# A change to a kernel

A Trainium2 kernel in Tile. Each change is traced through the code before it is run; then its result is given, and at the end why.

## The inputs

From the reference program:

~~~python
D_MODEL = 1024
BATCH = 1
SEQ = 1024
DEPTH = 1
CHUNK = 64
SUB = 16
N_SUB = CHUNK // SUB
EPS = 1e-6
A_HEADS = 8
A_DK = 128
A_KEY = A_HEADS * A_DK
A_DV = D_MODEL // A_HEADS
B_HEADS = 4
B_KEY = D_MODEL // 2
B_DK = B_KEY // B_HEADS
B_DV = D_MODEL // B_HEADS
B_RANK = 16
B_GATE_NORM = 16.0
C_HEADS = 8
C_DK = 128
C_KEY = C_HEADS * C_DK
C_DV = D_MODEL // C_HEADS
C_CONV = 4
C_QKV = 2 * C_KEY + D_MODEL
D_FF = 4 * D_MODEL
N_BRANCH = 3
SPLITS = (A_KEY, A_KEY, D_MODEL, D_MODEL,
          B_KEY, B_KEY, D_MODEL, B_RANK, D_MODEL,
          C_QKV, C_HEADS, C_HEADS, D_MODEL,
          N_BRANCH * D_MODEL)
N_IN = 2 * A_KEY + 2 * D_MODEL + 2 * B_KEY + 2 * D_MODEL + B_RANK + C_QKV + 2 * C_HEADS + D_MODEL + N_BRANCH * D_MODEL
kernel_name = 'hybrid_hgrn2_gla_gdn_encoder'
_first_inputs = setup_inputs
_narrow_inputs = setup_inputs
~~~

The reference program's inputs, by name, type and shape:

~~~text
x: float32 [1, 1024, 1024]
ln_mix_pre: float32 [1, 1024]
ln_mix_post: float32 [1, 1024]
ln_mlp_pre: float32 [1, 1024]
ln_mlp_post: float32 [1, 1024]
w_in: float32 [1, 1024, 14368]
hgrn_lb_logits: float32 [1, 1024]
gla_w_gk: float32 [1, 16, 512]
gla_b_gk: float32 [1, 512]
gdn_conv: float32 [1, 4, 3072]
gdn_a_log: float32 [1, 8]
gdn_dt_bias: float32 [1, 8]
hgrn_onorm: float32 [1, 128]
gla_onorm: float32 [1, 256]
gdn_onorm: float32 [1, 128]
w_out: float32 [1, 1024, 1024]
w_up: float32 [1, 1024, 4096]
w_down: float32 [1, 4096, 1024]
~~~

## The kernel

This version passes the check below. Parts that the changes do not touch are left out, as marked.

~~~python
from contextlib import ExitStack
import numpy as np
import concourse.bass as bass
import concourse.tile as tile
from concourse import mybir
from concourse._compat import with_exitstack
F32 = mybir.dt.float32
F32R = mybir.dt.float32r
I32 = mybir.dt.int32
AF = mybir.ActivationFunctionType
ALU = mybir.AluOpType
AX = mybir.AxisListType
PSUM = bass.MemoryType.PSUM
DRAM = bass.MemoryType.DRAM
P = 128
T = 1024
D = 1024
NK = 8
EPS = 1e-6
DK = 128
SLOT = 528
BIG = 1040
NEG = -1e30
LEVELS = (0, 1, 2, 4, 8, 16)
WTILES, UTILES, UIN, BIN, DEPTH, PLAIN = 26, 10, 5, 4, 5, 3
OFF = {}
# ... lines 27 to 32 left out
def _cols(name, start, n):
    return (OFF[name] + start, n)
# ... lines 35 to 51 left out
def layout(inputs):
    f = {k: np.asarray(v) for k, v in inputs.items()}
    w, up = f["w_in"][0], f["w_up"][0]
    def tiled(m):
        k, n = m.shape
        return np.ascontiguousarray(m.reshape(k // P, P, n).transpose(1, 0, 2))
    def take(segs):
        return tiled(np.concatenate([w[:, s:s + n] for s, n in segs], axis=1))
    def percol(v):
        return np.ascontiguousarray(v.reshape(-1, P).T)
    def rows(v):
        return np.ascontiguousarray(np.broadcast_to(v.reshape(1, -1), (P, v.size)))
    i = np.arange(P)
    masks = np.zeros((P, 6, 64), np.float32)
    masks[:, 0] = i[:, None] == 2 * np.arange(64)[None]
    masks[:, 1] = i[:, None] // 2 == np.arange(64)[None]
    for n, h in enumerate(LEVELS[2:]):
        blk = np.arange(64)[None] // h
        masks[:, 2 + n] = (i[:, None] // (2 * h) == blk) & (i[:, None] % (2 * h) < h)
    consts = np.zeros((P, 5, P), np.float32)
    consts[:, 4, :64] = i[:, None] % 64 == np.arange(64)[None]
# ... lines 73 to 76 left out
    return {
# ... lines 78 to 92 left out
        "dtb": rows(f["gdn_dt_bias"][0]),
        "masks": masks,
        "consts": consts,
    }
class Pipe:
    def __init__(self, ctx, tc, a, out):
        self.tc, self.nc, self.a, self.out = tc, tc.nc, a, out
        pool = lambda name, bufs=1, **k: ctx.enter_context(tc.tile_pool(name=name, bufs=bufs, **k))
        self.const = pool("const")
        self.hold = ExitStack()
        ctx.enter_context(tc.tile_pool(name="edge", bufs=1, side="right")).tile([P, 8], F32, name="edge")
        self.hp = self.hold.enter_context(tc.tile_pool(name="h", bufs=1, side="right"))
        self.dram = pool("scratch", space=DRAM)
        self.psum = ctx.enter_context(ExitStack())
        self.banks = ExitStack()
        self.pj = self.banks.enter_context(tc.tile_pool(name="pj", bufs=5, space=PSUM))
        self.mx = self.banks.enter_context(tc.tile_pool(name="mx", bufs=3, space=PSUM))
# ... lines 110 to 112 left out
    def name(self, s):
        self.n += 1
        return f"{s}_{self.n}"
    def scratch(self, s, shape):
        return self.dram.tile(list(shape), F32, name=self.name(s))
    def bank(self, s="mx"):
        return self.mx.tile([P, 512], F32, name=self.name(s), tag="mx")
    def pbank(self):
        return self.pj.tile([P, 512], F32, name=self.name("pj"), tag="pj")
    def m(self, s):
        return self.mp.tile([P, SLOT], F32, name=self.name(s), tag="m")
    def c(self, s):
        return self.cp.tile([P, 512], F32, name=self.name(s), tag="c")
    def e(self, s):
        return self.ep.tile([P, 512], F32, name=self.name(s), tag="e")
    def big(self, s, dt=F32, n=1024):
        return self.wp.tile([P, BIG], dt, name=self.name(s), tag="w")[:, :n]
    def w4(self, s, dt=F32):
        return self.big(s, dt)
    def tiny(self, s, n):
        return self.tp.tile([P, 64], F32, name=self.name(s), tag="tiny")[:, :n]
    def split(self, raw, hi, lo):
        return self.nc.scalar.copy(hi, raw), self.nc.vector.tensor_tensor(lo, raw, hi, ALU.subtract)
    def load_w(self, src, nk, width, late=None):
        with self.tc.high_priority(offset=self.ahead):
            return self._load_w(src, nk, width, late)
    def _load_w(self, src, nk, width, late):
        per = 1024 // width
        out = []
        for c in range(0, nk, per):
# ... lines 143 to 146 left out
            hi, lo = (pool.tile([P, BIG], F32R, name=self.name(n), tag="w")[:, :m * width] for n in ("whi", "wlo"))
# ... lines 148 to 151 left out
    def product(self, bank, stat, mov, close=True, opened=False, more=False):
        n = len(stat)
        def mm(x, y, first, last):
            self.nc.tensor.matmul(bank, x, y, start=first and not (opened or more), stop=last and close, skip_group_check=more)
        for k in range(n):
            (sh, sl), (mh, ml) = stat[k], mov[k]
            mm(sh, mh, k == 0, False)
            mm(sh, ml, False, False)
            mm(sl, mh, False, k == n - 1)
    def rsqrt(self, x, n):
        v = self.nc.vector
        y, t = self.tiny("rs_y", n), self.tiny("rs_t", n)
        v.tensor_scalar(y.bitcast(I32), x.bitcast(I32), 1, None, ALU.logical_shift_right)
        v.tensor_scalar(y.bitcast(I32), y.bitcast(I32), -1.0, float(0x5F3759DF), ALU.mult, ALU.add)
        v.tensor_scalar(x, x, -0.5, None, ALU.mult)
        for i in range(3):
            v.tensor_tensor(t, y, y, ALU.mult)
            v.tensor_tensor(t, t, x, ALU.mult)
            v.scalar_tensor_tensor(x if i == 2 else y, t, 1.5, y, ALU.add, ALU.mult)
    def soon(self):
        return self.tc.high_priority(offset=self.evac)
    def rstd(self, ms, eps):
        v = self.nc.vector
        y, t, h = self.tiny("rq_y", 1), self.tiny("rq_t", 1), self.tiny("rq_h", 1)
        self.nc.scalar.activation(y, ms, AF.Sqrt, bias=eps)
        v.tensor_scalar(h, ms, eps, -0.5, ALU.add, ALU.mult)
        v.reciprocal(y, y)
        v.tensor_tensor(t, y, y, ALU.mult)
        v.tensor_tensor(t, t, h, ALU.mult)
        v.scalar_tensor_tensor(h, t, 1.5, y, ALU.add, ALU.mult)
        return h
def load_consts(p):
    nc, c, a = p.nc, p.const, p.a
    cs = c.tile([P, 5, P], F32, name="cs")
    nc.sync.dma_start(cs, a["consts"])
    p.ident, p.tri, p.neg, p.ones = (cs[:, i, :] for i in range(4))
    p.fold = cs[:, 4, 0:64]
    p.lnpre = c.tile([P, 8], F32, name="lnpre")
    nc.sync.dma_start(p.lnpre, a["lnpre"])
def load_more(p):
    nc, c, a = p.nc, p.const, p.a
    mk = c.tile([P, 6, 64], F32, name="mk")
    nc.sync.dma_start(mk, a["masks"])
    p.masks = mk.bitcast(I32)
    for n, w in (("onorm", 512), ("lbl", 8), ("bgk", 4), ("alog", 8), ("dtb", 8)):
        t = c.tile([P, w], F32, name=n)
        nc.sync.dma_start(t, a[n])
        setattr(p, n, t)
    p.conv = c.tile([P, 24, 4], F32, name="conv")
    nc.sync.dma_start(p.conv, a["conv"])
    nc.vector.tensor_scalar(p.onorm, p.onorm, 0.5, None, ALU.mult)
def lower_bound(p):
    nc, v = p.nc, p.nc.vector
    mx, e, lb, om = (p.const.tile([P, 8], F32, name=n) for n in ("lb_mx", "lb_e", "lb", "lb_om"))
    v.tensor_copy(mx, p.lbl)
    v.tensor_tensor(e, p.lbl, mx, ALU.subtract)
    nc.scalar.activation(e, e, AF.Exp)
    v.reciprocal(mx, e)
    v.tensor_tensor(e, e, mx, ALU.mult)
    v.tensor_tensor(lb, e, e, ALU.subtract)
    v.tensor_scalar(lb, lb, 0.0, 1.0, ALU.max, ALU.min)
    v.tensor_scalar(om, lb, -1.0, 1.0, ALU.mult, ALU.add)
    p.lb, p.om = lb, om
def stage_in(p):
    nc, v = p.nc, p.nc.vector
    hi = p.hp.tile([P, NK, T], F32R, name="hT_hi", tag="hi")
    lo = p.hp.tile([P, NK, T], F32R, name="hT_lo", tag="lo")
    p.h = (hi, lo)
    def front(t):
        xs = []
        for j in range(2):
            xt = p.stage.tile([P, D], F32, name=p.name("x_in"), tag="x_in", bufs=4)
# ... lines 224 to 229 left out
        for xt in xs:
            junk, ms = p.stage.tile([P, D], F32, name=p.name("junk"), tag="junk"), p.tiny("ms_x", 1)
# ... lines 232 to 235 left out
    def back(t, xs):
        dst = slice(t * P, (t + 2) * P)
        for k0 in range(0, NK, 2):
            b = p.bank("xT")
            for i in range(2):
                for j in range(2):
                    o = (2 * i + j) * P
                    nc.tensor.transpose(b[:, o:o + P], xs[j][:, (k0 + i) * P:(k0 + i + 1) * P], p.ident)
            for i in range(2):
                k, s = k0 + i, b[:, 2 * i * P:2 * (i + 1) * P]
                nc.scalar.activation(hi[:, k, dst], s, AF.Identity, scale=p.lnpre[:, k:k + 1])
                v.scalar_tensor_tensor(lo[:, k, dst], s, p.lnpre[:, k:k + 1], hi[:, k, dst], ALU.mult, ALU.subtract)
    xs = front(0)
    yield
# ... lines 250 to 254 left out
def h_moving(p, half):
    s = slice(half * 512, half * 512 + 512)
    return [(p.h[0][:, k, s], p.h[1][:, k, s]) for k in range(NK)]
def h_stationary(p, t):
    s = slice(t * P, (t + 1) * P)
    return [(p.h[0][:, k, s], p.h[1][:, k, s]) for k in range(NK)]
def channel(w, j):
    return [(hi[:, j * P:(j + 1) * P], lo[:, j * P:(j + 1) * P]) for hi, lo in w]
def bc(ap, shape):
    return ap.broadcast_to(list(shape))
def small_part(p):
    nc, v, act = p.nc, p.nc.vector, p.nc.scalar
    wgk = p.m("wgk")[0:16, :512]
    nc.sync.dma_start(wgk, p.a["wgk"])
    sm = []
    for half in range(2):
        b = p.bank("smT")
        for c in range(4):
            nc.tensor.transpose(b[0:16, c * P:(c + 1) * P], p.narrow[:, half * 4 + c, 0:16], p.ident)
        s = p.m("sm")[0:16, :512]
        act.copy(s, b[0:16, :])
        sm.append(s)
    cab = p.narrow[:, :, 16:32].rearrange("p c (s h) -> p c s h", s=2)
    p.beta = p.const.tile([P, 64], F32, name="beta")
    act.activation(p.beta.rearrange("p (h c) -> p h c", h=8), cab[:, :, 1, :].rearrange("p c h -> p h c"), AF.Sigmoid)
    fb = []
    def decay_exp(heads):
        for hd in heads:
            for half in range(2):
                b = p.bank("fb")
                nc.tensor.matmul(b, wgk[:, hd * P:(hd + 1) * P], sm[half], start=True, stop=True)
                x, t = p.e("fbx"), p.m("fbt")[:, :512]
                act.activation(x, b, AF.Identity, bias=p.bgk[:, hd:hd + 1])
                act.activation(t, x, AF.Abs)
                act.activation(t, t, AF.Exp, scale=-1.0)
                fb.append((hd, half, x, t))
    def decay_log():
        for _, _, x, t in fb:
            act.activation(t, t, AF.Ln, bias=1.0)
            v.scalar_tensor_tensor(x, x, 0.0, t, ALU.min, ALU.subtract)
    def decay_end():
        for hd, half, x, t in fb:
            act.activation(x, x, AF.Exp, scale=1.0 / 16.0)
            p.fbd[hd, half] = p.scratch("fb", [P, 512])
            nc.scalar.dma_start(p.fbd[hd, half], x)
        fb.clear()
    p.dtd, p.fbd = {}, {}
    la = p.tiny("la", 64)
    u, t1 = p.tiny("sp_u", 64), p.tiny("sp_t", 64)
    ea = p.tiny("ea", 8)
    act.activation(ea, p.alog, AF.Exp)
    u3 = u.rearrange("p (h c) -> p h c", h=8)
    v.tensor_tensor(u3, cab[:, :, 0, :].rearrange("p c h -> p h c"), bc(p.dtb.unsqueeze(2), [P, 8, 8]), ALU.add)
    act.activation(t1, u, AF.Abs)
    act.activation(t1, t1, AF.Exp, scale=-1.0)
    decay_exp(range(4))
    act.activation(t1, t1, AF.Ln, bias=1.0)
    v.scalar_tensor_tensor(u, u, 0.0, t1, ALU.max, ALU.add)
    v.tensor_scalar(ea, ea, -1.0, None, ALU.mult)
    v.tensor_tensor(la.rearrange("p (h c) -> p h c", h=8), u3, bc(ea.unsqueeze(2), [P, 8, 8]), ALU.mult)
    decay_log()
    b = p.bank("cum")
    nc.tensor.matmul(b[:, 0:64], p.tri, la, start=True, stop=True)
    nc.tensor.matmul(b[:, 64:128], p.ones, la, start=True, stop=True)
    nc.tensor.matmul(b[0:64, 128:256], la, p.tri, start=True, stop=True)
    keep = lambda n, s=64: p.const.tile([P, s], F32, name=n)
    p.bcol, p.alast, p.ebcol, p.ekd = keep("bcol"), keep("alast"), keep("ebcol"), keep("ekd")
    v.tensor_copy(p.bcol, b[:, 0:64])
    v.tensor_tensor(p.ekd, b[:, 64:128], p.bcol, ALU.subtract)
    act.activation(p.ekd, p.ekd, AF.Exp)
    act.activation(p.alast, b[:, 64:128], AF.Exp)
    act.activation(p.ebcol, p.bcol, AF.Exp)
    br = p.m("brow")
    v.tensor_copy(br[0:64, 0:128], b[0:64, 128:256])
    act.activation(br[0:64, 128:256], br[0:64, 0:128], AF.Exp)
    p.brow, p.ebrow = p.scratch("brow", [64, P]), p.scratch("ebrow", [64, P])
    nc.sync.dma_start(p.brow, br[0:64, 0:128])
    nc.sync.dma_start(p.ebrow, br[0:64, 128:256])
    decay_end()
    yield
    for h in range(8):
        for half in range(2):
            bb = p.e("browb").rearrange("p (c i) -> p c i", c=4)
            r0 = h * 8 + half * 4
            nc.sync.dma_start(bb, p.brow[r0:r0 + 4, :].partition_broadcast(P))
            for c in range(4):
                v.scalar_tensor_tensor(bb[:, c, :], bb[:, c, :], p.bcol[:, r0 + c:r0 + c + 1], p.neg,
                                       ALU.subtract, ALU.add)
            act.activation(bb, bb, AF.Exp)
            d = p.scratch("dt", [P, 4, P])
            nc.scalar.dma_start(d, bb)
            p.dtd[h, half] = d
        if h % 2:
            yield
def conv_silu(p, project, ct, s):
    nc, v, act = p.nc, p.nc.vector, p.nc.scalar
    pad, acc = p.big("pad", n=BIG), p.big(s)
    v.memset(pad[:, 0:3], 0.0)
    for half in range(2):
        b, t = project(half), slice(half * 512, half * 512 + 512)
        with p.soon():
            act.copy(pad[:, 3 + half * 512:515 + half * 512], b)
            act.activation(acc[:, t], b, AF.Identity, scale=p.conv[:, ct, 3:4])
    for j in range(3):
        v.scalar_tensor_tensor(acc, pad[:, j:j + T], p.conv[:, ct, j:j + 1], acc, ALU.mult, ALU.add)
    act.activation(acc, acc, AF.Silu)
    return acc
def projected(p, w):
    def run(half):
        b = p.pbank()
        p.product(b, w, h_moving(p, half))
        return b
    return run
def keys_part(p, w, pair):
    nc, v = p.nc, p.nc.vector
    for j in range(2):
        h = 2 * pair + j
        full = conv_silu(p, projected(p, channel(w, j)), 8 + h, "ks")
        for half in range(2):
            ks = full[:, half * 512:half * 512 + 512]
            d = p.scratch("ks", [P, 512])
            nc.scalar.dma_start(d, ks)
            p.ksd[h, half] = d
            kb = p.bank("kk")
            for c in range(4):
                kc = ks[:, c * P:(c + 1) * P]
                nc.tensor.matmul(kb[:, c * P:(c + 1) * P], kc, kc, start=True, stop=True)
            dt = p.m("dt_in")[:, :512]
            nc.sync.dma_start(dt.rearrange("p (c i) -> p c i", c=4), p.dtd[h, half])
            nt = p.m("nt")[:, :512]
            v.tensor_tensor(nt, kb, dt, ALU.mult)
            n4 = nt.rearrange("p (c s i) -> p c s i", c=4, s=2)
            for a in range(2):
                r0 = a * 64 + h * 8 + half * 4
                nc.sync.dma_start(p.dgd[r0:r0 + 4].rearrange("c j i -> j c i"), n4[a * 64:a * 64 + 64, :, a, :])
            p.ntd[h, half] = p.scratch("nt", [64, 4, 64])
            nc.sync.dma_start(p.ntd[h, half], n4[0:64, :, 1, :])
def solve_part(p):
    nc, v = p.nc, p.nc.vector
    keep = lambda n, s=64: p.const.tile([P, s], F32, name=n)
    def turn(x, dst):
        w = p.m("turn")[:, :P]
        v.memset(w, 0.0)
        for a in (0, 64):
            v.tensor_copy(w[a:a + 64, a:a + 64], x[a:a + 64, :])
        b = p.bank("turn")
        nc.tensor.matmul(b[:, 0:64], w, p.fold, start=True, stop=True)
        v.tensor_copy(dst, b[:, 0:64])
    p.early.close()
    yp = p.early.enter_context(p.tc.tile_pool(name="solve", bufs=1, reuse_waits="tile"))
    sv = yp.tile([P, 64, 64], F32, name="sv", tag="y16")
    for i in range(4):
        nc.sync.dma_start(sv[:, 16 * i:16 * i + 16, :], p.dgd[:, 16 * i:16 * i + 16, :])
    diag = sv.rearrange("p j i -> p (j i)")[:, 0:4096:65]
    rows, brows = p.tiny("rows", 64), p.tiny("brows", 64)
    turn(p.beta, brows)
    v.tensor_scalar(rows, diag, EPS, None, ALU.add)
    p.rsqrt(rows, 64)
    v.scalar_tensor_tensor(brows, brows, -1.0, rows, ALU.mult, ALU.mult)
    turn(rows, p.rk)
    p.nrb, p.skbe, p.skd = keep("nrb"), keep("skbe"), keep("skd")
    v.scalar_tensor_tensor(p.nrb, p.rk, -1.0, p.beta, ALU.mult, ALU.mult)
    v.tensor_tensor(p.skbe, p.nrb, p.ebcol, ALU.mult)
    v.tensor_tensor(p.skd, p.rk, p.ekd, ALU.mult)
    yield
    v.tensor_tensor(sv, sv, bc(brows.unsqueeze(1), [P, 64, 64]), ALU.mult)
    yield
    v.tensor_tensor(sv, sv, bc(rows.unsqueeze(2), [P, 64, 64]), ALU.mult)
    v.memset(diag, 1.0)
    yield
    for j in range(1, 63):
        n = 63 - j
        lim = 512 // n
        for c0 in range(0, j, lim):
            m = min(lim, j - c0)
            t3 = yp.tile([P, 512], F32, name=p.name("sv_t"), tag="sv_t", bufs=2)[:, :m * n].rearrange("p (c i) -> p c i", c=m)
            v.tensor_tensor(t3, bc(sv[:, j, j + 1:64].unsqueeze(1), [P, m, n]),
                            bc(sv[:, c0:c0 + m, j:j + 1], [P, m, n]), ALU.mult)
            v.tensor_tensor(sv[:, c0:c0 + m, j + 1:64], sv[:, c0:c0 + m, j + 1:64], t3, ALU.add)
        yield
    p.zsd = p.scratch("zs", [P, 64, 64])
    nc.sync.dma_start(p.zsd, sv)
    p.xsd = p.scratch("xs", [64, 64, 64])
    for i0 in range(0, 64, 8):
        xt = p.m("xt")[0:64, :512].rearrange("p (i j) -> p i j", i=8)
        v.tensor_copy(xt, sv[0:64].rearrange("p j i -> p i j")[:, i0:i0 + 8, :])
        nc.sync.dma_start(p.xsd[:, i0:i0 + 8, :], xt)
    yield
def blocks(t, h):
    return t.rearrange("p (n two h) -> p n two h", two=2, h=h)
def linear_attention(p, q, qx, k, f, v_at, dv, o_out, ss_out):
    nc, v, act, mm = p.nc, p.nc.vector, p.nc.scalar, p.nc.tensor.matmul
    at = p.big("at")
    st = None
    nc.gpsimd.memset(at, 0.0)
    at3 = at.rearrange("p (c i) -> p c i", c=8)
    k3 = k.rearrange("p (c i) -> p c i", c=8)
    q3 = q.rearrange("p (c i) -> p c i", c=8)
    def put(lev, h, data, c=slice(0, 8)):
        dst = at.rearrange("p (c n two h) -> p c n two h", c=8, two=2, h=h)
        dst = dst[:, c, :, 0 if lev == 0 else 1, :]
        n = 64 // h
        mask = bc(p.masks[:, lev, :].rearrange("p (n h) -> p n h", h=h).unsqueeze(1), [P, c.stop - c.start, n, h])
        v.copy_predicated(dst, mask, data.rearrange("p c (n h) -> p c n h", h=h))
    def update(h):
        fb, qb, kb = blocks(f, h), blocks(q, h), blocks(k, h)
        n = 512 // h
        first, second = fb[:, :, 0, h - 1:h], fb[:, :, 1, h - 1:h]
        v.tensor_tensor(qb[:, :, 1, :], qb[:, :, 1, :], bc(first, [P, n, h]), ALU.mult)
        v.tensor_tensor(kb[:, :, 0, :], kb[:, :, 0, :], bc(second, [P, n, h]), ALU.mult)
        v.tensor_tensor(second, second, first, ALU.mult)
    b = p.bank("E").rearrange("p (c i) -> p c i", c=8)
    for c in range(8):
        mm(b[:, c, 0:64], k3[:, c, :], q3[:, c, 0:128:2], start=True, stop=True)
    put(0, 1, b[:, :, 0:64])
    f2, q2, k2 = blocks(f, 1), blocks(q, 1), blocks(k, 1)
    fe, fo = f2[:, :, 0, 0], f2[:, :, 1, 0]
    v.tensor_tensor(k2[:, :, 0, 0], k2[:, :, 0, 0], fo, ALU.mult)
    v.tensor_tensor(q2[:, :, 0, 0], q2[:, :, 0, 0], fe, ALU.mult)
    qx0 = qx.rearrange("p (c s i) -> p c s i", c=8, s=2)
    fo4 = f.rearrange("p (c i two) -> p c i two", c=8, two=2)[:, :, :, 1]
    qo4 = q.rearrange("p (c i two) -> p c i two", c=8, two=2)[:, :, :, 1]
    v.tensor_tensor(qo4, qx0[:, :, 0, :], fo4, ALU.mult)
    v.tensor_tensor(q2[:, :, 1, 0], q2[:, :, 1, 0], fe, ALU.mult)
    v.tensor_tensor(fo, fo, fe, ALU.mult)
    v.tensor_copy(qx0[:, :, 1, :].rearrange("p c (n h) -> p c n h", h=2),
             q.rearrange("p (c n two h) -> p c n two h", c=8, two=2, h=2)[:, :, :, 1, :])
    for c0 in (0, 4):
        b = p.bank("L12").rearrange("p (c i) -> p c i", c=4)
        for j in range(4):
            c = c0 + j
            mm(b[:, j, :], k3[:, c, :], qx[:, c * P:(c + 1) * P], start=True, stop=True)
        put(1, 1, b[:, :, 0:64], slice(c0, c0 + 4))
        put(2, 2, b[:, :, 64:128], slice(c0, c0 + 4))
    update(2)
    for lev, h in ((3, 4), (4, 8), (5, 16)):
        b = p.bank("L").rearrange("p (c i) -> p c i", c=8)
        qb = q.rearrange("p (c n two h) -> p c n two h", c=8, two=2, h=h)
        for c in range(8):
            mm(b[:, c, 0:64], k3[:, c, :], qb[:, c, :, 1, :], start=True, stop=True)
        put(lev, h, b[:, :, 0:64])
        update(h)
    b = p.bank("L32").rearrange("p (c i) -> p c i", c=8)
    for c in range(8):
        for s in (0, 64):
            mm(b[s:s + 32, c, 0:32], k3[:, c, s:s + 32], q3[:, c, s + 32:s + 64], start=True, stop=True)
    for s in (0, 64):
        act.copy(at3[s:s + 32, :, s + 32:s + 64], b[s:s + 32, :, 0:32])
    update(32)
    b = p.bank("L64").rearrange("p (c i) -> p c i", c=8)
    for c in range(8):
        mm(b[0:64, c, 0:64], k3[:, c, 0:64], q3[:, c, 64:128], start=True, stop=True)
    act.copy(at3[0:64, :, 64:128], b[0:64, :, 0:64])
    update(64)
    kt = []
    for c0 in (0, 4):
        b = p.bank("kT")
        for j in range(4):
            nc.tensor.transpose(b[:, j * P:(j + 1) * P], k3[:, c0 + j, :], p.ident)
        t = p.m("kT")[:, :512]
        act.copy(t, b)
        kt += [t[:, j * P:(j + 1) * P] for j in range(4)]
    per = 512 // dv
    for c0 in range(0, 8, per):
        sb = p.bank("Sd").rearrange("p (c i) -> p c i", c=per)
        ob = p.bank("o").rearrange("p (c i) -> p c i", c=per)
        for j in range(per):
            mm(sb[:, j, :], kt[c0 + j], v_at(c0 + j), start=True, stop=True)
        for j in range(per):
            c = c0 + j
            mm(ob[:, j, :], at3[:, c, :], v_at(c), start=True, stop=c == 0)
            if c:
                mm(ob[:, j, :], q3[:, c, :], st[:, :dv], start=False, stop=True)
            if c < 7:
                new = p.sp.tile([P, 256], F32, name=p.name("S"), tag="S")
                if c:
                    v.scalar_tensor_tensor(new[:, :dv], st[:, :dv], f[:, c * P + 127:c * P + 128], sb[:, j, :],
                                           ALU.mult, ALU.add)
                else:
                    v.tensor_copy(new[:, :dv], sb[:, j, :])
                st = new
        evac_o(p, ob, per, dv, c0, o_out, ss_out)
def evac_o(p, ob, per, dv, c0, o_out, ss_out):
    nc, act = p.nc, p.nc.scalar
    o = p.m("o")[:, :512]
    act.copy(o.rearrange("p (c i) -> p c i", c=per), ob)
    o3 = o.rearrange("p (c i) -> p c i", c=per)
    for j in range(per):
        junk = p.gp.tile([P, 256], F32, name=p.name("junk"), tag="gt")
        act.activation(junk[:, :dv], o3[:, j, :], AF.Square, accum_out=ss_out[:, c0 + j:c0 + j + 1])
        o_out.append(o3[:, j, :])
def decay_part(p, w, pair):
    nc, act = p.nc, p.nc.scalar
    for j in range(2):
        h = 2 * pair + j
        for half in range(2):
            b = p.pbank()
            p.product(b, channel(w, j), h_moving(p, half))
            f, k = p.m("f")[:, :512], p.m("k")[:, :512]
            with p.soon():
                act.activation(f, b, AF.Sigmoid)
                act.activation(k, b, AF.Sigmoid, scale=-1.0)
            act.activation(f, f, AF.Identity, scale=p.om[:, h:h + 1], bias=p.lb[:, h:h + 1])
            act.activation(k, k, AF.Identity, scale=p.om[:, h:h + 1])
            p.fad[h, half], p.kad[h, half] = p.scratch("fa", [P, 512]), p.scratch("ka", [P, 512])
            nc.scalar.dma_start(p.fad[h, half], f)
            nc.scalar.dma_start(p.kad[h, half], k)
def even(t):
    return t.rearrange("p (i two) -> p i two", two=2)[:, :, 0]
def odd(t):
    return t.rearrange("p (c i two) -> p c i two", c=4, two=2)[:, :, :, 1]
def first64(t):
    return t.rearrange("p (c s i) -> p c s i", c=4, s=2)[:, :, 0, :]
def a_project(p, w, h):
    nc, act = p.nc, p.nc.scalar
    q, qx, k, f = (p.big(n) for n in ("q", "qx", "k", "f"))
    for half in range(2):
        t = slice(half * 512, half * 512 + 512)
        b = p.pbank()
        p.product(b, w, h_moving(p, half))
        with p.soon():
            act.activation(even(q[:, t]), even(b), AF.Silu)
            act.activation(first64(qx[:, t]), odd(b), AF.Silu)
        nc.sync.dma_start(k[:, t], p.kad[h, half])
        nc.sync.dma_start(f[:, t], p.fad[h, half])
    return q, qx, k, f
def b_project(p, w, h):
    nc, act = p.nc, p.nc.scalar
    q, qx, k, f = (p.big(n) for n in ("q", "qx", "k", "f"))
    for half in range(2):
        t = slice(half * 512, half * 512 + 512)
        bq = p.pbank()
        p.product(bq, channel(w, 0), h_moving(p, half))
        s = DK ** -0.5
        with p.soon():
            act.activation(even(q[:, t]), even(bq), AF.Copy, scale=s)
            act.activation(first64(qx[:, t]), odd(bq), AF.Copy, scale=s)
        bk = p.pbank()
        p.product(bk, channel(w, 1), h_moving(p, half))
        with p.soon():
            act.copy(k[:, t], bk)
        nc.sync.dma_start(f[:, t], p.fbd[h, half])
    return q, qx, k, f
def token_pairs(p, w):
    for t in range(0, 8, 2):
        b = p.pbank().rearrange("p (t n) -> p t n", t=2)
        for j in range(2):
            p.product(b[:, j, :], h_stationary(p, t + j), w)
        yield t, b
def first_project(p, w, ready):
    tiles = []
    p.narrow = p.m("narrow")[:, :256].rearrange("p (t n) -> p t n", t=8)
    for t in range(8):
        if t % 2 == 0:
            ready()
        if t % 4 == 0:
            vt = p.w4("v").rearrange("p (t n) -> p t n", t=4)
        b = p.pbank()
        p.product(b[:, :288], h_stationary(p, t), w)
        with p.soon():
            p.nc.scalar.copy(vt[:, t % 4, :], b[:, 0:256])
            p.nc.vector.tensor_copy(p.narrow[:, t, :], b[:, 256:288])
        tiles.append(vt[:, t % 4, :])
    return tiles
def v_project(p, w):
    tiles = []
    for t, b in token_pairs(p, w):
        if t % 4 == 0:
            vt = p.w4("v").rearrange("p (t n) -> p t n", t=4)
        with p.soon():
            p.nc.scalar.copy(vt[:, t % 4:t % 4 + 2, :], b)
        tiles += [vt[:, t % 4, :], vt[:, t % 4 + 1, :]]
    return tiles
def c_project(p, w, h):
    q, vv = (conv_silu(p, projected(p, channel(w, i)), i * 16 + h, n) for i, n in enumerate(("cq", "cv")))
    return q, vv
def delta_rule(p, st, qs, vs, g, part, o_out, ss_out, sq_out):
    nc, v, act, mm = p.nc, p.nc.vector, p.nc.scalar, p.nc.tensor.matmul
    slots = [(j, c) for j in range(2) for c in range(2)]
    half, c0 = part // 2, part % 2 * 2
    rows = [(2 * g + j) * 8 + part * 2 for j in range(2)]
    first, last = part == 0, part == 3
    t0 = slice(part * 256, part * 256 + 256)
    def col(t, a=0, b=P):
        return t[a:b].rearrange("p (h c) -> p h c", c=8)[:, 2 * g:2 * g + 2, part * 2:part * 2 + 2]
    def one(t, j, c):
        return t[:, rows[j] + c:rows[j] + c + 1]
    def four(t):
        return t.rearrange("p (j c i) -> p j c i", j=2, c=2)
    def at_slot(t, j, c):
        return t[:, (2 * j + c) * P:(2 * j + c + 1) * P]
    k, dt, xl, eb = (p.c(n) for n in ("k_in", "dt_in", "xl", "eb"))
    z = p.m("z")[:, :512]
    z4, x5 = four(z), xl.rearrange("p (s j c i) -> p s j c i", s=2, j=2, c=2)
    z3 = z.rearrange("p (c i) -> p c i", c=4)
    x3 = xl.rearrange("p (s c i) -> p s c i", s=2, c=4)
    nc.gpsimd.memset(z3[64:128, :, 0:64], 0.0)
    for j in range(2):
        h, r = 2 * g + j, slice(rows[j], rows[j] + 2)
        r64 = slice(64 + rows[j], 66 + rows[j])
        nc.sync.dma_start(k[:, j * 256:j * 256 + 256], p.ksd[h, half][:, c0 * P:c0 * P + 256])
        nc.sync.dma_start(four(dt)[:, j], p.dtd[h, half][:, c0:c0 + 2, :])
        nc.sync.dma_start(four(eb)[:, j], p.ebrow[r, :].partition_broadcast(P))
        nc.sync.dma_start(z4[0:64, j, :, 0:64], p.zsd[r].rearrange("c j i -> j c i"))
        nc.sync.dma_start(z4[64:128, j, :, 64:128], p.zsd[r64].rearrange("c j i -> j c i"))
        nc.sync.dma_start(x5[0:64, 0, j], p.xsd[r].rearrange("c j i -> j c i"))
        nc.sync.dma_start(x5[0:64, 1, j], p.ntd[h, half][:, c0:c0 + 2, :])
    v.tensor_tensor(x5[0:64, 1], x5[0:64, 1], bc(col(p.rk, 0, 64).unsqueeze(3), [64, 2, 2, 64]), ALU.mult)
    b = p.bank("VT")
    b3 = b.rearrange("p (c i) -> p c i", c=4)
    for c in range(4):
        mm(b3[64:128, c, 0:64], x3[0:64, 1, c, :], x3[0:64, 0, c, :], start=True, stop=True)
    vt = x3[64:128, 0]
    v.tensor_tensor(x5[64:128, 0], four(b)[64:128, :, :, 0:64], bc(col(p.nrb, 64, 128).unsqueeze(3), [64, 2, 2, 64]), ALU.mult)
    b = p.bank("Z12").rearrange("p (c i) -> p c i", c=4)
    for c in range(4):
        mm(b[0:64, c, 0:64], vt[:, c, :], z3[64:128, c, 64:128], start=True, stop=True)
    v.tensor_copy(z3[0:64, :, 64:128], b[0:64, :, 0:64])
    b = p.bank("kTc")
    for c in range(4):
        nc.tensor.transpose(b[:, c * P:(c + 1) * P], k[:, c * P:(c + 1) * P], p.ident)
    kd, vb = p.c("kd"), p.m("vb")[:, :512]
    v.tensor_tensor(four(kd), four(b), bc(col(p.skd).unsqueeze(3), [P, 2, 2, P]), ALU.mult)
    b = p.bank("vTc")
    for j, c in slots:
        nc.tensor.transpose(at_slot(b, j, c), vs[j][:, t0][:, c * P:(c + 1) * P], p.ident)
    v.tensor_tensor(four(vb), four(b), bc(col(p.beta).unsqueeze(3), [P, 2, 2, P]), ALU.mult)
    at = p.m("atc")[:, :512]
    b = p.bank("kq")
    for j, c in slots:
        mm(at_slot(b, j, c), at_slot(k, j, c), qs[j][:, t0][:, c * P:(c + 1) * P], start=True, stop=True)
    for j, c in slots:
        v.scalar_tensor_tensor(at_slot(at, j, c), at_slot(b, j, c), one(p.rk, j, c), at_slot(dt, j, c), ALU.mult, ALU.mult)
    sq, qd = p.m("sq")[:, :512], p.m("qd")[:, :512]
    for j in range(2):
        act.activation(sq[:, j * 256:j * 256 + 256], qs[j][:, t0], AF.Square)
    b = p.bank("ssq")
    for c in range(4):
        mm(b[:, c:c + 1], sq[:, c * P:(c + 1) * P], p.ones[:, 0:1], start=True, stop=True)
    v.tensor_copy(sq_out, b[:, 0:4].rearrange("p (j c) -> p j c", j=2))
    for j in range(2):
# ... lines 696 to 698 left out
    for c in range(2):
        begun, end = not (first and c == 0), last and c == 1
        b = p.bank("vS").rearrange("p (j s i) -> p j s i", j=2, s=2)
        if begun:
            for j in range(2):
                mm(b[:, j, 1, :], at_slot(k, j, c), st[j][:, :P], start=True, stop=True)
            for j in range(2):
                v.scalar_tensor_tensor(at_slot(vb, j, c), b[:, j, 1, :], one(p.skbe, j, c), at_slot(vb, j, c), ALU.mult, ALU.add)
        for j in range(2):
            mm(b[:, j, 0, :], z3[:, 2 * j + c, :], at_slot(vb, j, c), start=True, stop=True)
        act.copy(four(vn)[:, :, c, :], b[:, :, 0, :])
        if not end:
            b = p.bank("dS")
            for j in range(2):
                mm(b[:, j * P:(j + 1) * P], at_slot(kd, j, c), at_slot(vn, j, c), start=True, stop=True)
        for j in range(2):
            if begun:
                mm(ob[:, 2 * j + c, :], at_slot(qd, j, c), st[j][:, :P], start=True, stop=False)
            mm(ob[:, 2 * j + c, :], at_slot(at, j, c), at_slot(vn, j, c), start=not begun, stop=True)
        for j in range(0 if end else 2):
            new = p.sp.tile([P, 256], F32, name=p.name("S"), tag="S")
# ... lines 720 to 727 left out
    for j, c in slots:
        junk = p.gp.tile([P, 256], F32, name=p.name("junk"), tag="gt")
        act.activation(junk[:, :P], at_slot(o, j, c), AF.Square, accum_out=ss_out[:, j, c:c + 1])
        o_out[j].append(at_slot(o, j, c))
def gates(p, w, onorm, o, rstd, y, first, store):
    nc, v, act = p.nc, p.nc.vector, p.nc.scalar
    for t, b in token_pairs(p, w):
        sg = p.gp.tile([P, 2, 256], F32, name=p.name("gs"), tag="gs")
# ... lines 736 to 738 left out
        gt = p.gp.tile([P, 2, 128], F32, name=p.name("gt"), tag="gt")
        v.scalar_tensor_tensor(gt, sg[:, :, 128:256], 1.0, sg[:, :, 0:128], ALU.add, ALU.mult)
        v.tensor_tensor(gt, gt, bc(onorm.unsqueeze(1), [P, 2, 128]), ALU.mult)
        y2 = y[t // 4][:, t % 4:t % 4 + 2, :]
        for j in range(2):
            dst = y2[:, j, :] if first else gt[:, j, :]
            v.scalar_tensor_tensor(dst, o[t + j], rstd[:, t + j:t + j + 1], gt[:, j, :], ALU.mult, ALU.mult)
        if not first:
            v.tensor_tensor(y2, y2, gt, ALU.add)
        if store is not None:
            nc.sync.dma_start(store[t * P:(t + 2) * P, :].rearrange("(t p) n -> p t n", p=P), y2)
ORDER = """
first small lb d0 a00 A00 VB0 k0 k1 k2 k3 a01 d1 inv1 d2 A01 inv12 b0 B0 Ga00 d3 inv18 Ga01 Gb00 solved
Gb01 c00 a10 c01 C0 VA1 A10 Gc00 c11 Gc01 a11 A11 b1 VB1 B1 c10 Gb10 Ga10 Ga11 C1 a20 VA2 A20
a21 Gb11 Gc10 A21 b2 VB2 B2 c20 Gb20 Ga20 c21 Gc11 C2 a30 VA3 Ga21 Gb21 A30 a31 Gc20 A31 b3 VB3 B3
c30 Gb30 Gc21 Ga31 c31 Ga30 C3 Gb31 Gc30 Gc31
""".split()
def mixers(p):
    nc, v = p.nc, p.nc.vector
    a = p.a
    p.rk = p.const.tile([P, 64], F32, name="rk")
# ... lines 760 to 768 left out
    def advance(n):
        def run():
            for _ in range(n):
                next(solver, None)
        return [(None, run)]
    def solved():
        for _ in solver:
            pass
        p.early.close()
        p.late = ExitStack()
        p.cp = p.late.enter_context(p.tc.tile_pool(name="cp", bufs=10, reuse_waits="tile"))
    G = [{} for _ in range(4)]
    def start(g):
        for n, w in (("ra", 16), ("rb", 8), ("rc", 16), ("sq", 16)):
            G[g][n] = p.rp.tile([P, w], F32, name=p.name(n), tag=n)
        G[g]["oa"], G[g]["ob"], G[g]["oc"] = [[], []], [[]], [[], []]
    def values(n, g):
        def run(w):
            G[g][n] = v_project(p, w)
        return [(w256((n, g)), run)]
    def a_in(g, j):
        def run(w):
            G[g]["A", j] = a_project(p, w, 2 * g + j)
        return [(w128(("A", 2 * g + j)), run)]
    def b_in(g):
        def run(w):
            G[g]["B"] = b_project(p, w, g)
        return [(w256(("B", g)), run)]
    def c_in(g, j):
        def run(w):
            G[g]["C", j] = c_project(p, w, 2 * g + j)
        return [(w256(("C", 2 * g + j)), run)]
    def mix_a(g, j):
        def run():
            if "oa" not in G[g]:
                start(g)
            linear_attention(p, *G[g].pop(("A", j)), lambda t: G[g]["VA"][t][:, j * 128:(j + 1) * 128], 128,
                             G[g]["oa"][j], G[g]["ra"][:, j * 8:j * 8 + 8])
        return [(None, run)]
    def mix_b(g):
        def run():
            linear_attention(p, *G[g].pop("B"), lambda t: G[g]["VB"][t], 256, G[g]["ob"][0], G[g]["rb"][:, 0:8])
        return [(None, run)]
    def mix_c(g):
        def run():
            st = [None, None]
            qs, vs = zip(*(G[g].pop(("C", j)) for j in range(2)))
            for part in range(4):
                s = slice(part * 2, part * 2 + 2)
                rc, sq = (G[g][n].rearrange("p (j t) -> p j t", j=2)[:, :, s] for n in ("rc", "sq"))
                delta_rule(p, st, qs, vs, g, part, G[g]["oc"], rc, sq)
        return [(None, run)]
    def gate(branch, g, j):
        def run(w):
            H = G[g]
# ... lines 824 to 858 left out
    def keys(pair):
        return [(w256(("ck", pair)), lambda w: keys_part(p, w, pair))]
    def decays(pair):
        return [(w256(("af", pair)), lambda w: decay_part(p, w, pair))]
    small = small_part(p)
    more = [(None, lambda: next(small))]
    def first():
        with p.tc.tile_pool(name="stage", bufs=1) as p.stage:
            stage = stage_in(p)
            next(stage)
            load(order[0])
            load(order[1])
            G[0]["VA"] = first_project(p, loaded.pop(order[0]), lambda: next(stage))
        p.early = ExitStack()
        p.ep = p.early.enter_context(p.tc.tile_pool(name="early", bufs=8, reuse_waits="tile"))
        load_more(p)
# ... lines 875 to 886 left out
    def load(i):
        if i not in loaded:
            loaded[i] = p.load_w(*steps[i][0])
# ... lines 890 to 898 left out
def out_proj(p):
    nc, v, act = p.nc, p.nc.vector, p.nc.scalar
    hi = p.hp.tile([P, NK, T], F32R, name="h2_hi", tag="hi")
    lo = p.hp.tile([P, NK, T], F32R, name="h2_lo", tag="lo")
    p.x1d = [p.scratch("x1", [P, D]) for _ in range(8)]
    def lift(t):
# ... lines 905 to 911 left out
        for c in range(2):
# ... lines 913 to 915 left out
            yh = p.mp.tile([P, SLOT], F32R, name=p.name("yh"), tag="m")[:, :512]
            yl = p.mp.tile([P, SLOT], F32R, name=p.name("yl"), tag="m")[:, :512]
# ... lines 918 to 920 left out
    def mult(yT):
        banks = []
        for c in range(2):
            b = p.pbank()
            p.product(b, yT, w[c])
            banks.append(b)
        return banks
    def residual(t, banks):
        e, ms = p.tiny("e_o", 1), p.tiny("ms_o", 2)
        xs = []
        for c in range(2):
            x, z = p.first.tile([P, 512], F32, name=p.name("x_res"), tag="first"), p.m("mixed")[:, :512]
# ... lines 933 to 948 left out
    def turn(t, h2):
        for c in range(2):
            b = p.bank("h2T")
            for k in range(4):
                nc.tensor.transpose(b[:, k * P:(k + 1) * P], h2[c][:, k * P:(k + 1) * P], p.ident)
            b3 = b.rearrange("p (k i) -> p k i", k=4)
            d = (slice(None), slice(4 * c, 4 * c + 4), slice(t * P, (t + 1) * P))
            p.split(b3, hi[d], lo[d])
    yT = [lift(0), lift(1)]
# ... lines 958 to 980 left out
def up_first(p):
    act = p.nc.scalar
    w = []
    with p.tc.high_priority(offset=0):
        for q in range(0, 4, 2):
            raw = p.w4("wraw")
            p.nc.sync.dma_start(raw.rearrange("p (k n) -> p k n", n=512), p.a["wup"][0][:, q:q + 2, :])
            for i in range(2):
                if q + i == 0:
                    hi, lo = (p.mp.tile([P, SLOT], F32R, name=p.name(n), tag="m")[:, :512] for n in ("whi", "wlo"))
                else:
                    both = (p.wq if q == 0 else p.wp).tile([P, BIG], F32R, name=p.name("wboth"), tag="w")
# ... lines 993 to 995 left out
    def run():
        p.u0 = {}
        for j in range(2):
            for i in range(2):
                b = p.pbank()
                stat = [(hi[:, k * P:(k + 1) * P], lo[:, k * P:(k + 1) * P]) for hi, lo in w[2 * i:2 * i + 2] for k in range(4)]
                p.product(b, stat, h_moving(p, j))
                t = p.first.tile([P, 512], F32, name=p.name("u0"), tag="first")
                act.activation(t, b, AF.Relu)
                act.activation(t, t, AF.Square)
                p.u0[i, j] = t
    return run
def mlp(p):
    nc, v, act = p.nc, p.nc.vector, p.nc.scalar
    ps_pool = p.psum.enter_context(p.tc.tile_pool(name="ps", bufs=8, space=PSUM, reuse_waits="tile"))
    left = ExitStack()
    wp = left.enter_context(p.tc.tile_pool(name="mw", bufs=WTILES, reuse_waits="tile"))
    upper = ExitStack()
    up = upper.enter_context(p.tc.tile_pool(name="mu", bufs=UTILES, reuse_waits="tile"))
    comb = ExitStack()
    cp = comb.enter_context(p.tc.tile_pool(name="comb", bufs=1, side="right", reuse_waits="tile"))
    def bank():
        return ps_pool.tile([P, 512], F32, name=p.name("ps"), tag="ps")
    def wt(s, dt=F32):
        return wp.tile([P, 512], dt, name=p.name(s), tag="mw")
    def ut(s):
        return up.tile([P, 512], F32, name=p.name(s), tag="mu")
    def halves(raw):
        hi, lo = wt("whi", F32R), wt("wlo", F32R)
        p.split(raw, hi, lo)
        return hi, lo
    def add(dst, x, y):
        v.tensor_tensor(dst, x, y, ALU.add)
    def sub(dst, x, y):
        v.tensor_tensor(dst, x, y, ALU.subtract)
    hi, lo = p.h
    def block(kh, j):
        r = (slice(None), slice(4 * kh, 4 * kh + 4), slice(512 * j, 512 * j + 512))
        return hi[r], lo[r]
    B = {"11": block(0, 0), "12": block(0, 1), "21": block(1, 0), "22": block(1, 1)}
    T = {}
    for n in ("T1", "T2", "T3"):
        T[n] = tuple(cp.tile([P, 4, 512], F32R, name=n + x) for x in ("hi", "lo"))
    T["T4"] = B["12"]
    def combine(k):
        r = {}
        for n in ("11", "12", "21", "22"):
            r[n] = ut("r" + n)
            add(r[n], B[n][0][:, k, :], B[n][1][:, k, :])
        sub(r["11"], r["12"], r["11"])
        sub(r["12"], r["22"], r["12"])
        sub(r["22"], r["22"], r["11"])
        sub(r["21"], r["21"], r["22"])
        for n, x in (("T1", "11"), ("T3", "12"), ("T2", "22")):
            p.split(r[x], T[n][0][:, k, :], T[n][1][:, k, :])
        return r["21"]
    def mov(x):
        return [(x[0][:, k, :], x[1][:, k, :]) for k in range(4)]
    def stat(w):
        return [(w[0][:, k * P:(k + 1) * P], w[1][:, k * P:(k + 1) * P]) for k in range(4)]
    ud = {}
    def keep(n, m, t):
        ud[n, m] = p.scratch("ud", [P, 512])
        nc.gpsimd.dma_start(ud[n, m], t)
    def squared(t):
        act.activation(t, t, AF.Relu)
        act.activation(t, t, AF.Square)
    def spread(m, c):
        a11, a21, a12, a22 = c
        s1, s2, s3, s4 = (ut(f"us{i}") if m < PLAIN else first(f"us{i}") for i in range(1, 5))
        keep("A11", m, a11)
        keep("A12", m, a12)
        keep("A22", m, a22)
        add(s1, a21, a22)
        sub(s2, s1, a11)
        sub(s3, a11, a21)
        sub(s4, a12, s2)
        for i, t in enumerate((s1, s2, s3, s4)):
            keep(f"S{i + 1}", m, t)
    def first(s):
        return p.first.tile([P, 512], F32, name=p.name(s), tag="first")
    def load_up(m):
        with p.tc.high_priority(offset=p.ahead):
            raw = [wt("uraw") for _ in range(4)]
            for q in range(4):
                nc.sync.dma_start(raw[q], p.a["wup"][m, :, q, :])
        return raw
# ... lines 1083 to 1100 left out
    def up_fast(m, raw):
# ... lines 1102 to 1115 left out
        X, Z, Y = bank(), bank(), bank()
# ... lines 1117 to 1146 left out
    dp = right.enter_context(p.tc.tile_pool(name="dw", bufs=1, side="right", reuse_waits="tile"))
    def cached(n, kk):
        return dp.tile([P, 512], F32, name=p.name(n), tag=f"{n}{kk}")
    def acc(s):
        return [dp.tile([P, 512], F32, name=f"{s}_{tt}") for tt in range(4)]
    c22, c12 = ([cached(n, kk) for kk in range(16)] for n in "cb")
    q1, q5 = (acc(n) for n in ("q1", "q5"))
    uin = [dp.tile([P, 512], F32, name=p.name("uin"), tag=f"uin{i}") for i in range(UIN)]
    b21 = [dp.tile([P, 512], F32, name=p.name("b21"), tag=f"b21{i}") for i in range(BIN)]
    c11 = [cached("a", kk) for kk in range(16)]
    u2 = acc("u2")
    row = dp.tile([P, 1024], F32, name="row3")
    turns = [0, 0]
    def load_u(n, kk):
        i = turns[0]
        turns[0] += 1
        t = uin[i] if i < UIN else dp.tile([P, 512], F32, name=p.name("uin"), tag=f"uin{i % UIN}")
        return t, nc.sync.dma_start(t, ud[n, kk])
    def operand(n, kk, get):
# ... lines 1166 to 1168 left out
        if n == "B21" or n == "T4":
            i = turns[1]
            turns[1] += 1
            t = b21[i] if i < BIN else dp.tile([P, 512], F32, name=p.name("b21"), tag=f"b21{i % BIN}")
# ... lines 1173 to 1192 left out
        def get(t, kk, kh, nh):
            with p.tc.high_priority(offset=p.ahead), p.tc.issue_after(ins.ins):
                nc.sync.dma_start(t, p.a["wdown"][kk, :, kh, nh, :])
# ... lines 1196 to 1202 left out
    def tiles(u, tt):
        return [(u[0][:, tt * P:(tt + 1) * P], u[1][:, tt * P:(tt + 1) * P])]
# ... lines 1205 to 1226 left out
    def partial(t, z, ms, c):
        act.activation(spare(t, 2), z, AF.Square, scale=D ** -0.5, accum_out=ms[:, c:c + 1])
    def spare(t, i):
        return cached("c", t % 4 * 4 + i)
    def finish(t, zs, x1, ms, first):
        v.tensor_scalar(ms[:, 2:3], ms[:, first:first + 1], EPS, None, ALU.add)
        r = p.rstd(ms[:, 1 - first:2 - first], ms[:, 2:3])
        for c in (first, 1 - first):
            s = slice(c * 512, (c + 1) * 512)
            o = spare(t, 3) if t > 3 and c != first else zs[c]
            v.scalar_tensor_tensor(o, zs[c], r, row[:, s], ALU.mult, ALU.mult)
            v.tensor_tensor(o, o, x1[c], ALU.add)
            nc.sync.dma_start(p.out[t * P:(t + 1) * P, s], o)
    def residual(t):
        x1 = [spare(t, c) for c in range(2)]
        for c in range(2):
            nc.gpsimd.dma_start(x1[c], p.x1d[t][:, c * 512:(c + 1) * 512])
        return x1
    low = []
    def high(tt):
        ms = p.tiny("ms_f", 3)
        add(u2[tt], Z[tt], u2[tt])
        partial(tt, q1[tt], ms, 0)
        partial(tt, u2[tt], ms, 1)
        finish(tt, [q1[tt], u2[tt]], residual(tt), ms, 0)
    def wait(tt):
        hs = p.tiny("ms_g", 3)
        partial(4 + tt, q5[tt], hs, 1)
        low.append((hs, residual(4 + tt)))
    Y, X = [bank() for _ in range(4)], [bank() for _ in range(4)]
# ... lines 1257 to 1259 left out
    Z = [bank() for _ in range(4)]
# ... lines 1261 to 1272 left out
def hybrid_encoder_kernel(ctx: ExitStack, tc: tile.TileContext, a: dict, out: bass.AP):
    p = Pipe(ctx, tc, a, out)
    p.tp = ctx.enter_context(tc.tile_pool(name="tiny", bufs=12))
    p.eps = p.const.tile([P, 1], F32, name="eps")
    p.nc.vector.memset(p.eps, EPS)
    p.nc.scalar.activation(p.tiny("warm", 1), p.eps, AF.Sqrt)
    with ExitStack() as mid:
        p.wp = mid.enter_context(tc.tile_pool(name="w", bufs=16))
        p.mp = mid.enter_context(tc.tile_pool(name="m", bufs=17))
        with ExitStack() as mix:
            p.sp, p.gp, p.rp = (mix.enter_context(tc.tile_pool(name=n, bufs=b)) for n, b in (("sp", 4), ("gp", 2), ("rp", 2)))
            mixers(p)
            p.late.close()
        p.first = p.hold.enter_context(tc.tile_pool(name="first", bufs=4, side="right", reuse_waits="tile"))
        p.wq = mid.enter_context(tc.tile_pool(name="wq", bufs=5, reuse_waits="tile"))
# ... lines 1288 to 1290 left out
_INS = ['x', 'ln_mix_pre', 'ln_mix_post', 'ln_mlp_pre', 'ln_mlp_post', 'w_in', 'hgrn_lb_logits', 'gla_w_gk',
        'gla_b_gk', 'gdn_conv', 'gdn_a_log', 'gdn_dt_bias', 'hgrn_onorm', 'gla_onorm', 'gdn_onorm', 'w_out',
        'w_up', 'w_down']
def kernel(**inputs):
# ... lines 1295 to 1298 left out
    for name, v in layout({n: inputs[n] for n in _INS}).items():
        v = np.ascontiguousarray(v)
        arrays[f"in_{name}_dram"] = v
        args[name] = nc.dram_tensor(f"in_{name}_dram", v.shape, mybir.dt.from_np(v.dtype), kind="ExternalInput").ap()
    out = nc.dram_tensor("out_0_dram", (T, D), F32, kind="ExternalOutput").ap()
# ... lines 1304 to 1308 left out
~~~

## The check

Each version is built for the chip and then run in the instruction-level simulator with its race detector on. The run must end, and the outputs must be finite and agree with the reference within bounds. A version can fail by a data race, a semaphore race, a deadlock, NaN or inf, wrong values, a read of memory that it has not written, or a refusal by the build. The simulator fills memory that was never written with NaN and refuses most reads of bytes that still belong to an earlier tile. Tile gives a tile its slot at its first write; tiles of one tag take their slots in the order in which the code first writes them, while other ready work may be reordered; a deadlock over slots is found when the kernel is built.

## Change 1, to the kernel above

~~~diff
--- before.py
+++ after.py
@@ -464,8 +464,10 @@
         v.tensor_tensor(kb[:, :, 0, :], kb[:, :, 0, :], bc(second, [P, n, h]), ALU.mult)
         v.tensor_tensor(second, second, first, ALU.mult)
     b = p.bank("E").rearrange("p (c i) -> p c i", c=8)
+    quads = range(0, P, 32)
     for c in range(8):
-        mm(b[:, c, 0:64], k3[:, c, :], q3[:, c, 0:128:2], start=True, stop=True)
+        for s in quads:
+            mm(b[s:s + 32, c, s // 2:s // 2 + 16], k3[:, c, s:s + 32], q3[:, c, s:s + 32:2], start=True, stop=True)
     put(0, 1, b[:, :, 0:64])
     f2, q2, k2 = blocks(f, 1), blocks(q, 1), blocks(k, 1)
     fe, fo = f2[:, :, 0, 0], f2[:, :, 1, 0]
@@ -483,7 +485,10 @@
         b = p.bank("L12").rearrange("p (c i) -> p c i", c=4)
         for j in range(4):
             c = c0 + j
-            mm(b[:, j, :], k3[:, c, :], qx[:, c * P:(c + 1) * P], start=True, stop=True)
+            q2c = qx[:, c * P:(c + 1) * P].rearrange("p (s i) -> p s i", s=2)
+            b2 = b[:, j, :].rearrange("p (s i) -> p s i", s=2)
+            for s in quads:
+                mm(b2[s:s + 32, :, s // 2:s // 2 + 16], k3[:, c, s:s + 32], q2c[:, :, s // 2:s // 2 + 16], start=True, stop=True)
         put(1, 1, b[:, :, 0:64], slice(c0, c0 + 4))
         put(2, 2, b[:, :, 64:128], slice(c0, c0 + 4))
     update(2)
@@ -491,7 +496,9 @@
         b = p.bank("L").rearrange("p (c i) -> p c i", c=8)
         qb = q.rearrange("p (c n two h) -> p c n two h", c=8, two=2, h=h)
         for c in range(8):
-            mm(b[:, c, 0:64], k3[:, c, :], qb[:, c, :, 1, :], start=True, stop=True)
+            for s in quads:
+                n = slice(s // (2 * h), (s + 32) // (2 * h))
+                mm(b[s:s + 32, c, s // 2:s // 2 + 16], k3[:, c, s:s + 32], qb[:, c, n, 1, :], start=True, stop=True)
         put(lev, h, b[:, :, 0:64])
         update(h)
     b = p.bank("L32").rearrange("p (c i) -> p c i", c=8)
~~~

### Trace

1. The diff, hunk by hunk.
 - Hunk 1, bank "E" (tag "mx", 3 slots, one bank each): adds `quads = range(0, P, 32)`, that is 0, 32, 64, 96. One 128x64 matmul per chunk becomes four of 32x16, at partitions `s:s + 32` and columns `s // 2:s // 2 + 16`. `put(0, 1, b[:, :, 0:64])` is unchanged.
 - Hunk 2, bank "L12": one 128x128 matmul per chunk becomes four with a [32, 2, 16] output. Both `put` calls are unchanged.
 - Hunk 3, bank "L" for (lev, h) = (3, 4), (4, 8), (5, 16): the same quartering, with block range `n = slice(s // (2 * h), (s + 32) // (2 * h))`. `put(lev, h, b[:, :, 0:64])` is unchanged.
 No pool, tag, DMA or hand-written semaphore changes.

2. Shapes in hunk 1. `b` is [P, 512] viewed as c=8, i=64.
 - s=0: `k3[:, c, 0:32]` is [128, 32], `q3[:, c, 0:32:2]` is [128, 16], and the output is b[0:32, c, 0:16].
 - s=32: the output is b[32:64, c, 16:32], from q positions 32, 34, ..., 62.
 - s=96: the output is b[96:128, c, 48:64], from q positions 96 to 126.
 Contraction stays over 128 partitions, and each output shape equals M x N. The shapes agree.

3. Are outputs that start at partition 32 or 96 legal for TensorE? The Trainium skill's page TensorE: Matmul & The Clock Gate takes the column tile from where the output starts in PSUM, at 0/32/64/96, and col-tiles outputs at partitions 32j:32j+32. All four starts are in that list, M=32 matches the strip, and the operands start at partition 0. The stated rule closes legality; whether the builder has a narrower check for 96 is not visible.

4. Does `start=True` in one quadrant damage another? Each product is a single matmul with start and stop, so nothing accumulates afterwards. The Trainium skill's page PSUM — Partial Sum Buffer says first_mm clears bits, not data, over the bank and the quadrants written. Chunk c=1 in quadrant 0 clears the bits of chunk c=0's columns in that quadrant but leaves the data, and no later matmul adds onto those columns. No stored value is lost.

5. Do the blocks cover what the masks select?
 - Mask 0 is `i == 2 * n`. For i in 32..63, n is 16..31, exactly s//2..s//2+15.
 - Mask 1 is `i // 2 == n`, which has the same range.
 - For h=2 to 16, the mask needs `i // (2h) == n // h`. For h=16 and s=64, i//32=2, so n//16=2 and n is 32..47: the columns written for s=64.
 - Every 2h is at most 32, so no selected pair crosses a quadrant.
 Selected elements are all computed.

6. Hunk 2 indices. `q2c` is [128, 2, 64] from one chunk of qx: half 0 holds the level-1 queries, half 1 the level-2 queries copied by `qx0[:, :, 1, :]`. `b2` is the 128 columns of chunk j viewed as (2, 64). For s=32 the output is partitions 32..63, columns 16..31 and 80..95, and the moving operand has matching columns. Both are 32 elements wide, inside one bank.

7. Hunk 3 indices. For h=4, s=0 gives n=0..3, so 4 blocks of 4 = 16 columns; s=96 gives n=12..15. For h=8, s=32 gives n=2..3, 16 columns. For h=16, s=96 gives n=3..3, 16 columns. Destination columns s//2..s//2+15 equal n*h. All are correct.

8. Could the new matmuls and the VectorE read of the bank race? All writes and the `put` read go to one tile `b`, and Tile derives the dependency from the accesses. Matmuls complete in program order on TensorE, and different column tiles may share a bank. No unordered pair appears. The next "mx" tile waits on the release of the previous accessors, as before.

9. Who writes what `put` reads? The line is `v.copy_predicated(dst, mask, data.rearrange("p c (n h) -> p c n h", h=h))` with data `b[:, :, 0:64]`. That access pattern names all 128 partitions and all 8x64 columns. Per chunk the matmuls now write partitions 0..31 columns 0..15, 32..63 columns 16..31, 64..95 columns 32..47 and 96..127 columns 48..63. That is 4 x 32 x 16 = 2048 of 8192 elements.
 Take partition 0, chunk 0, column 20: s=0 writes only columns 0..15 there, and s=32 writes column 20 only on partitions 32..63. No memset of `b` exists; `nc.gpsimd.memset(at, 0.0)` clears the destination in SBUF, not the bank. Three quarters of the source is unwritten under this tile.

10. Does the mask protect the read? It is zero at those places, so the old value never enters `at`, and the resulting numbers would be right. But the mask chooses what is written to `dst`; the data operand is streamed over its whole access pattern. The check refuses such a read of bytes that still belong to an earlier tile, whatever later becomes of the value.

11. What lies in those bytes? Tag "mx" has 3 slots, and before the first attention (`A00` in ORDER) they carried `xT`, `smT`, `fb` and `cum`. All three slots have therefore had tiles before "E", and the unwritten 6144 elements per chunk still belong to one of them. The failure is met at level 0 of the first call, independent of schedule.

12. Remaining places. In "L12", `put(1, 1, b[:, :, 0:64], ...)` and `put(2, 2, b[:, :, 64:128], ...)` read all 128 partitions where 16 of 64 columns are written per quadrant: the same gap. "L" repeats it three times. The neighbouring "L32" differs: it writes `b[s:s + 32, c, 0:32]` and copies exactly `b[s:s + 32, :, 0:32]`, so nothing unwritten is read there.
 The left-out lines do not touch this path; `linear_attention` and `bank` are printed whole.

13. Weighing. Arithmetic, indices, bits and ordering all close. One fault is certain on every schedule: the first `copy_predicated` from "E" reads PSUM bytes that this tile never wrote and that an earlier "mx" tile still owns. The expected first failure is that refused read. The residual doubts are a simulator that judges predicated reads by mask alone, which would let it pass, and a builder check on output partition 96, which would stop it earlier.

Verdict before the run: it reads memory that it has not written, or goes out of bounds (chance of passing: 9 in 100).

### Result

The version read memory that it had not written, or went out of bounds.

~~~text
RuntimeError: Attempt to read data for psum tensor E_187_1031 (id: 42) accessed memory that's potentially conflicting with
  - fb_129_715 (line 119, id: 33)
~~~

## Trying a fix

Steps 9 to 11 found it: `E_187_1031` (id 42) is the bank `put(0, 1, ...)` reads whole; `fb_129_715` (id 33), made at line 119 in `bank`, still owns the unwritten bytes. `put` must read only written blocks. Patching `put` also mends "L12" and "L".

~~~diff
--- before.py
+++ after.py
@@ -454,7 +454,8 @@
         dst = at.rearrange("p (c n two h) -> p c n two h", c=8, two=2, h=h)
         dst = dst[:, c, :, 0 if lev == 0 else 1, :]
-        n = 64 // h
-        mask = bc(p.masks[:, lev, :].rearrange("p (n h) -> p n h", h=h).unsqueeze(1), [P, c.stop - c.start, n, h])
-        v.copy_predicated(dst, mask, data.rearrange("p c (n h) -> p c n h", h=h))
+        for s in quads:
+            n, i = slice(s // (2 * h), (s + 32) // (2 * h)), slice(s // 2, s // 2 + 16)
+            mask = bc(p.masks[s:s + 32, lev, i].rearrange("p (n h) -> p n h", h=h).unsqueeze(1), [32, c.stop - c.start, 16 // h, h])
+            v.copy_predicated(dst[s:s + 32, :, n, :], mask, data[s:s + 32, :, i].rearrange("p c (n h) -> p c n h", h=h))
     def update(h):
         fb, qb, kb = blocks(f, h), blocks(q, h), blocks(k, h)
~~~

Each copy now reads exactly the 32 partitions and 16 columns per chunk that one quartered matmul wrote, and every mask element outside is zero, so `at` keeps its values. Mask, data and destination start in the same quadrant. The new risks are four times as many copies and narrower patterns whose chunk and block dimensions no longer merge, leaving three free dimensions. A builder limit there is the main doubt; bank and slot counts stay the same. Chance of passing: 87 in 100.

The patched version passed the check.

The run confirms that the patched `put` passes for "E", "L12" and "L"; the patched version was not run on a chip. The patch cures the fault, since `put` no longer reads elements its bank tile lacks. All quartered matmuls stay. For "L12" the account before the run is loose: there each quartered matmul writes 32 columns, 16 in each half, and each of the two `put` calls reads the 16 of its own half. The price is four predicated copies for each former one. No hunk was tested alone, and the printed code shows no further place to mend.

## Why change 1 failed

The deciding rule comes from the stated check and the message: a read by `copy_predicated` over an earlier tile's bytes is refused, and its mask does not excuse it. Before the change, `mm(b[:, c, 0:64], k3[:, c, :], ...)` and its "L12" and "L" counterparts wrote every element that `put` read.

By the code's masks, the stale elements are never selected into `at`, so a chip's results should be unharmed and only the checker objects; not run on a chip.

The trace in hindsight. The forecast before the run was right. Steps 9 and 11 decided it, and both hold. The result settles step 13's doubt about predicated reads: the simulator does not judge them by the mask alone. It also shows that output partition 96 did not stop the build, the doubt left in step 3. The fault that step 12 adds for "L12" and "L" lies in the same `put`, and the patched version removes it there through the same loop. No deciding step rested on left-out lines.

To carry over. When a matmul is cut down to the blocks that a mask selects, compare the elements it still writes with the whole access pattern of the predicated copy that reads the bank, because this check counts masked-off source elements as read.
